# A change to a kernel

A Trainium2 kernel in Tile. Each change is traced through the code before it is run; then its result is given, and at the end why.

## The inputs

From the reference program:

~~~python
D_MODEL = 1024
BATCH = 1
SEQ = 512
DEPTH = 1
HEAD_DIM = 64
N_HEADS_FOX = 8
N_HEADS_DIL = 8
D_FOX = N_HEADS_FOX * HEAD_DIM
D_DIL = N_HEADS_DIL * HEAD_DIM
D_MIX = D_FOX + D_DIL
D_PROJ = 3 * D_FOX + 3 * D_DIL + N_HEADS_FOX
DIL_PATTERNS = ((128, 1), (512, 4), (2048, 16))
BLOCK = 128
ROPE_THETA = 10000.0
N_GROUPS = 4
EXPERTS_PER_GROUP = 8
N_EXPERTS = N_GROUPS * EXPERTS_PER_GROUP
TOP_K_INNER = 2
D_EXPERT = 512
EPS = 1e-6
NEG = -1e30
FORGET_BIAS_INIT = 3.0
kernel_name = "hymba_fox_dilated_hmoe_block"
_drawn_inputs = setup_inputs
def setup_inputs(seed: int = 0) -> dict:
    key = jax.random.key(seed)
    ks = jax.random.split(key, 20)
    f32 = jnp.float32
    def nrm(k, shape, scale):
        return jax.random.normal(k, shape, f32) * scale
    def gain(k, shape):
        return 1.0 + 0.02 * jax.random.normal(k, shape, f32)
    return {
        "x": jax.random.normal(ks[0], (BATCH, SEQ, D_MODEL), f32),
        "norm_mix": gain(ks[1], (DEPTH, D_MODEL)),
        "w_in": nrm(ks[2], (DEPTH, D_MODEL, D_PROJ), D_MODEL ** -0.5),
        "b_forget": FORGET_BIAS_INIT + 0.1 * jax.random.normal(ks[3], (DEPTH, N_HEADS_FOX), f32),
        "q_norm_fox": gain(ks[4], (DEPTH, HEAD_DIM)),
        "k_norm_fox": gain(ks[5], (DEPTH, HEAD_DIM)),
        "q_norm_dil": gain(ks[6], (DEPTH, HEAD_DIM)),
        "k_norm_dil": gain(ks[7], (DEPTH, HEAD_DIM)),
        "out_norm_fox": gain(ks[8], (DEPTH, D_FOX)),
        "out_norm_dil": gain(ks[9], (DEPTH, D_DIL)),
        "w_out": nrm(ks[10], (DEPTH, D_MIX, D_MODEL), D_MIX ** -0.5),
        "norm_ffn": gain(ks[11], (DEPTH, D_MODEL)),
        "w_router_group": nrm(ks[12], (DEPTH, D_MODEL, N_GROUPS), D_MODEL ** -0.5),
        "b_router_group": nrm(ks[13], (DEPTH, N_GROUPS), 0.01),
        "w_router_expert": nrm(ks[14], (DEPTH, N_GROUPS, D_MODEL, EXPERTS_PER_GROUP), D_MODEL ** -0.5),
        "b_router_expert": nrm(ks[15], (DEPTH, N_GROUPS, EXPERTS_PER_GROUP), 0.01),
        "w_gate": nrm(ks[16], (DEPTH, N_EXPERTS, D_MODEL, D_EXPERT), D_MODEL ** -0.5),
        "w_up": nrm(ks[17], (DEPTH, N_EXPERTS, D_MODEL, D_EXPERT), D_MODEL ** -0.5),
        "w_down": nrm(ks[18], (DEPTH, N_EXPERTS, D_EXPERT, D_MODEL), D_EXPERT ** -0.5),
    }
def setup_inputs(seed=0):
    import zlib
    import numpy as np
    out = dict(_drawn_inputs(seed))
    spreads = {}
    factors = {'q_norm_fox': 10.724,
     'k_norm_fox': 3.373,
     'q_norm_dil': 3.165,
     'k_norm_dil': 3.597,
     'out_norm_dil': 9.021,
     'b_router_group': 29.127,
     'b_router_expert': 25.109,
     'out_norm_fox': 7.506,
     'norm_ffn': 5.72}
    for name, (base, spread) in spreads.items():
        noise = np.random.default_rng([zlib.crc32(name.encode()), seed]).standard_normal(out[name].shape)
        drawn = base * np.exp(spread * noise) if base else spread * noise
        out[name] = __import__('jax').numpy.asarray(drawn.astype(out[name].dtype))
    for name, factor in factors.items():
        out[name] = (out[name] * factor).astype(out[name].dtype)
    return out
~~~

## The kernel

This version passes the check below. Parts that the changes do not touch are left out, as marked.

~~~python
import math
from contextlib import ExitStack
import numpy as np
import concourse.bass as bass
import concourse.tile as tile
from concourse import mybir
from concourse.masks import make_identity
F32 = mybir.dt.float32
F32R = mybir.dt.float32r
BF16 = mybir.dt.bfloat16
FP16 = mybir.dt.float16
I32 = mybir.dt.int32
AF = mybir.ActivationFunctionType
OP = mybir.AluOpType
AX = mybir.AxisListType
PSUM = bass.MemoryType.PSUM
# ... lines 17 to 19 left out
FIRST = SEQ[0]
# ... lines 21 to 23 left out
PRM = dict(
    lag=[11, 12, 9, 5, 2, 2, 2, 0],
    steps=[(16, "q"), (19, "s0"), (19, "n0"), (21, "s1"), (21, "t0"), (22, "s2"), (22, "n1"), (22, "n2"),
        (24, "s3"), (24, "t1"), (25, "n3"), (26, "t2"), (28, "t3"), (30, "v"), (38, "m")],
    steps2=[(16, "q"), (18, "s0"), (19, "n0"), (21, "s1"), (22, "t0"), (22, "s2"), (22, "n1"), (23, "s3"),
        (24, "t1"), (24, "n2"), (25, "n3"), (26, "t2"), (28, "t3"), (30, "v"), (31, "m")],
    steps3=[(16, "q"), (19, "s0"), (19, "n0"), (20, "s1"), (21, "s2"), (21, "t0"), (21, "s3"), (23, "n1"),
        (24, "n2"), (24, "t1"), (25, "n3"), (25, "t2"), (26, "t3"), (27, "v"), (31, "m")],
    sw=[6, 9, 13, 13],
    bl=[14, 25, 23, 25],
    fg=[31, 62, 82],
    wo=[[115, 118, 114, 115], [126, 131, 127, 135], [135, 141, 141, 144], [145, 145, 146, 145]],
    rv=[[4, 0, 0], [4, 0, 1], [4, 0, 2], [4, 0, 3], [5, 0, 0], [5, 0, 1], [5, 0, 2], [7, 0, 1]],
    g=[5, 10, 7, 12, 6, 1, 1],
# ... lines 38 to 47 stand in the diff
def block(ctx, tc, A, out):
    nc = tc.nc
    v, act, pool, pe = nc.vector, nc.scalar, nc.gpsimd, nc.tensor
    ctx.enter_context(tc.manual_schedule())
    def spool(name, side, bufs=1):
        return tc.tile_pool(name=name, bufs=bufs, side=side, reuse_waits="tile")
# ... lines 54 to 58 left out
    pj = ctx.enter_context(tc.tile_pool(name="pj", bufs=2, space=PSUM))
    psS = ctx.enter_context(tc.tile_pool(name="psS", bufs=2, space=PSUM))
    psT = ctx.enter_context(tc.tile_pool(name="psT", bufs=2, space=PSUM))
    psO = ctx.enter_context(tc.tile_pool(name="psO", bufs=1, space=PSUM))
    psM = ctx.enter_context(tc.tile_pool(name="psM", bufs=1, space=PSUM))
    def pt_tile():
        return psT.tile([128, 4, 128], F32, name="pt")
    def warm(n):
        t = pt_tile()
        for j in range(n):
            pe.transpose(t[:, j % 4, :], ident, ident)
    ident = cp.tile([128, 128], F32, name="ident")
    make_identity(nc, ident)
# ... lines 72 to 75 left out
    colx = ks[:, 76:84]
# ... lines 77 to 80 left out
    hx = cp.tile([128, 4, 1024], F32, name="hx")
    xr = A["x"][0].rearrange("(i p) d -> p i d", p=128)
    xT = A["xt"].rearrange("(k p) t -> p k t", p=128)
    dmask = ap.tile([128, 512], F32, name="dmask", tag="bias1", bufs=1)
    cmask = ap.tile([128, 128], F32, name="cmask", bufs=1)
    ut = ap.tile([128, 512], F32, name="ut", tag="z", bufs=6)
    rope_t = ap.tile([128, 2, 2, 4, 64], F32, name="rope_t", tag="bias3", bufs=1)
    def bcast(a, n=128):
        return bass.AP(tensor=a.tensor, offset=a.offset, ap=[[0, n]] + list(a.ap))
    X = {}
# ... lines 91 to 98 left out
    def split_piece(p, j):
        n = ncol(p)
        at = SPLIT_AT[state["w"] % 6 if p != FIRST else 6 + j]
        return [t[:, a:a + 2 * n].rearrange("p (a c) -> p a c", a=2) for t, a in at]
    SPLIT_AT = [((wsu, 0), (wsu, 768)), ((wsu, 1536), (wsu, 2304)), ((wsa, 0), (wsa, 768)), ((wsa, 1536), (wsa, 2304)),
# ... lines 104 to 108 left out
    def load_w(p, parts=(0, 1, 2, 3), cut=(0, 2)):
# ... lines 110 to 113 left out
        for j in parts:
# ... lines 115 to 117 left out
            for lo, hi in zip(cut, cut[1:]):
                nc.sync.dma_start(w[j][:, lo:hi], src[:, lo:hi])
                yield
    def split_w(p, j, a=0, b=2):
# ... lines 122 to 125 left out
        raw, (hi, lo) = RW[p, j], W[p][j]
        act.activation(hi[:, a:b], raw[:, a:b], AF.Copy)
        v.tensor_sub(lo[:, a:b], raw[:, a:b], hi[:, a:b])
# ... lines 129 to 134 left out
    def load_xt(j):
        if j < 3:
            XR[j] = ap.tile([128, 2, 512], F32, name="xraw", tag=("PT0", "PT1", "bias3")[j], bufs=1)
        else:
            XR[j] = qkb[:, 1].rearrange("p (a b) d -> p a (b d)", a=2)
        cut = (0, 1, 2) if j == 0 else (0, 2)
        for lo, hi in zip(cut, cut[1:]):
            nc.sync.dma_start(XR[j][:, lo:hi], xT[:, 2 * j + lo:2 * j + hi, :])
            yield
    def split_x(j, cs=(0, 1)):
        if not X:
            X["h"] = ex.tile([128, 8, 512], F32R, name="xh")
            X["l"] = ex.tile([128, 8, 512], F32R, name="xl")
        xh, xl = X["h"], X["l"]
        for c in cs:
            k = 2 * j + c
            g = colv[:, k:k + 1]
            act.activation(xh[:, k, :], XR[j][:, c, :], AF.Copy, scale=g)
            v.scalar_tensor_tensor(xl[:, k, :], XR[j][:, c, :], g, xh[:, k, :], op0=OP.mult, op1=OP.subtract)
    def x_stat(i):
        scr = ap.tile([128, 1024], F32, name="scr", tag=("PT0", "PT1")[i % 2], bufs=1)
        act.activation(scr, hx[:, i, :], AF.Square, scale=1.0 / 32.0, accum_out=ms[:, i:i + 1])
    def x_rstd():
        pool.tensor_scalar(epsr, ms, EPS, None, op0=OP.add)
        pool.tensor_tensor(r_x, epsr, mhalf[:, 0:4], op=OP.pow)
        pool.tensor_scalar(epsr, epsr, EPS, None, op0=OP.mult)
    def load_rope():
        r = []
        for s in range(2):
            cs = ap.tile([128, 512], F32, name="cs", tag="z", bufs=6)
            nc.sync.dma_start(cs[:, :256], A["kt"][:, 256 * s:256 * s + 256])
            r.append(cs)
        gt = ap.tile([128, 512], F32, name="gains", tag="z", bufs=6)
        nc.sync.dma_start(gt[:, :K_GAIN], A["gains"])
        return r + [gt[:, :K_GAIN].rearrange("p (a s d) -> p a s d", a=2, s=2)]
    def prep_rope(r):
        for s in range(2):
            for a in range(2):
                pool.tensor_mul(rope_t[:, a, s], r[s][:, :256].rearrange("p (i d) -> p i d", d=64),
                                r[2][:, a, s].unsqueeze(1).to_broadcast([128, 4, 64]))
        for s in range(2):
            pool.tensor_scalar(rope_t[:, 1, s], rope_t[:, 1, s], -0.125, None, op0=OP.mult)
# ... lines 177 to 180 left out
    qkb = ex.tile([128, 2, 4, 256], F32, name="qkb")
    qks = ex.tile([128, 4, 512], F32R, name="qks")
# ... lines 183 to 185 left out
    def ip_mm(p, i, ks_):
        n = ncol(p)
        xh, xl = X["h"], X["l"]
# ... lines 189 to 195 left out
    def ip_half(p, i, half, mid):
        if half == 0 and (p, i) not in PJ:
            PJ[p, i] = pj.tile([128, 512], F32, name="pjt")
        ip_mm(p, i, range(4 * half, 4 * half + 2))
        mid()
        ip_mm(p, i, range(4 * half + 2, 4 * half + 4))
# ... lines 202 to 205 left out
    def ip_evac(p, i):
# ... lines 207 to 210 left out
        sq = ap.tile([128, 256], F32, name="sq", bufs=1)
# ... lines 212 to 239 left out
    def tr_qk(p):
        QT[p] = []
        for a in range(2):
# ... lines 243 to 245 left out
            hi, lo = (qks[:, 2 * a + x] for x in range(2))
# ... lines 247 to 256 left out
    def forget():
# ... lines 258 to 261 left out
        act.activation(e, a, AF.Exp, scale=-1.0)
# ... lines 263 to 276 left out
        v.scalar_tensor_tensor(b, b, -2.0, a, op0=OP.mult, op1=OP.add)
        yield
    def forget2():
# ... lines 280 to 282 left out
        csb = ap.tile([8, 512], F32, name="csb", tag="z", bufs=6)
# ... lines 284 to 286 left out
    def bias_load(p, i):
        n = 128 * (i + 1)
        b = ap.tile([128, 2, n], F32, name=f"bias{i}", bufs=(2, 1, 1, 1)[i])
        BI[p, i] = b
        nc.sync.dma_start(b, bcast(cscr[2 * p:2 * p + 2, :n]))
        pool.tensor_add(b[:, :, n - 128:n], b[:, :, n - 128:n], cmask.unsqueeze(1).to_broadcast([128, 2, 128]))
    Z, PT, SQ = {}, {}, {}
    rg = cp.tile([128, 2, 4], F32, name="rg")
    MH, ML = {}, {}
    for p in range(8):
        if p == 0:
            mhl = [ex.tile([128, 2, 4, 2, 128], F32R, name=f"mhl0{c}") for c in "ab"]
        elif p == 4:
            mhl = [ex.tile([128, 4, 4, 2, 128], F32R, name="mhl1")]
        MH[p], ML[p] = ([t[:, :, p % 4, j] for t in mhl] for j in range(2))
    def s_mm(p, i):
# ... lines 303 to 305 left out
        for h in range(2):
            d = slice(64 * h, 64 * h + 64)
            t = slice(128 * i, 128 * i + 128)
            for q, k in ((qh, kh), (qh, kl), (ql, kh)):
                pe.matmul(pss[h][:, :n], q[d, t], k[d, :n], start=(k is kh and q is qh), stop=(q is ql))
        sm = ap.tile([128, 3, 2], F32, name="sm", bufs=6)
        for h in range(2):
            z = ap.tile([128, 512], F32, name="z", bufs=6)
            bias = BI[p, i][:, h, :] if p < 4 else dmask[:, 384 - 128 * i:512]
            nm, l = sm[:, 0, h:h + 1], sm[:, 1, h:h + 1]
            v.tensor_tensor_reduce(out=z[:, :n], in0=pss[h][:, :n], in1=bias, scale=1.0, scalar=3e38,
                                   op0=OP.add, op1=OP.min, accum_out=nm)
            act.activation(z[:, :n], z[:, :n], AF.Exp, bias=nm, scale=-1.0, accum_out=l)
            Z[p, i, h] = (z, sm)
    def norm(p, i):
# ... lines 321 to 323 left out
        for h in range(2):
            z = Z[p, i, h][0]
            v.tensor_scalar(z[:, :n], z[:, :n], sm[:, 2, h:h + 1], None, op0=OP.mult)
    def p_tr(p, i):
        if i == 0:
            PT[p] = [ap.tile([128, 4, 512], F32, name=f"PT{h}", bufs=1) for h in range(2)]
        for h in range(2):
            t = pt_tile()
            z = Z.pop((p, i, h))[0]
            for j in range(i + 1):
                pe.transpose(t[:, j, :], z[:, 128 * j:128 * j + 128], ident)
            v.tensor_copy(PT[p][h][:, :i + 1, 128 * i:128 * i + 128], t[:, :i + 1, :])
    def pv(p):
# ... lines 337 to 344 left out
        for j, (hi, lo) in enumerate(zip(MH[p], ML[p])):
            ot = o4[:, m * j:m * j + m]
            act.activation(hi, ot, AF.Copy, scale=g)
            v.scalar_tensor_tensor(lo, ot, g, hi, op0=OP.mult, op1=OP.subtract)
        if p % 4 == 0:
            SQ[p // 4] = ap.tile([128, 512], F32, name="osum", bufs=1)
            act.activation(SQ[p // 4], o, AF.Square)
        else:
            sq = ap.tile([128, 512], F32, name="osq", tag="z", bufs=6)
            act.activation(sq, o, AF.Square)
            pool.tensor_add(SQ[p // 4], SQ[p // 4], sq)
    def ssq_mm(p):
# ... lines 357 to 359 left out
        sq = SQ.pop(g)
        m = psM.tile([128, 512], F32, name="pm")
        for i in range(4):
            pe.matmul(m[:, i:i + 1], sq[:, 128 * i:128 * i + 128], ones1, start=True, stop=True)
        v.tensor_scalar(rg[:, g], m[:, :4], 1.0 / 512.0, EPS, op0=OP.mult, op1=OP.add)
# ... lines 365 to 368 left out
    ORAW = ((3072, 3584, 0, 512), (1024, 1536, 2048, 2560))
    OUTS = [[(t, at + 1024 * k, at + 1024 * k + 512) for k, (t, at) in enumerate(x)]
            for x in ([(wsu, 0)] * 4, [(wsa, 0)] * 4, [(wsb, 0)] * 2 + [(wsu, 0)] * 2, [(wsa, 0)] * 4)]
    def load_wo(s, k):
        g, n = OPS[s]
        at = ORAW[s % 2][k]
        nc.sync.dma_start(wr[:, at:at + 1024].rearrange("p (k d) -> p k d", k=2),
                       w_out[:, 4 * g + k:4 * g + k + 2, 512 * n:512 * n + 512])
    def split_wo(s, k):
        i, (t, h, l) = ORAW[s % 2][k], OUTS[s][k]
        raw, hi, lo = wr[:, i:i + 512], t[:, h:h + 512], t[:, l:l + 512]
        act.activation(hi, raw, AF.Copy)
        v.tensor_sub(lo, raw, hi)
        WO[s, k] = (hi, lo)
# ... lines 383 to 395 left out
    def op_ev(s, i, ps, cut=(0, 512)):
        g, n = OPS[s]
        for lo, hi in zip(cut, cut[1:]):
            ns = slice(512 * n + lo, 512 * n + hi)
            v.scalar_tensor_tensor(hx[:, i, ns], ps[:, lo:hi], rg[:, g, i:i + 1], hx[:, i, ns], op0=OP.mult, op1=OP.add)
    at = {}
    LAG = PRM["lag"]
    def put(h, f, *a, front=False):
        x = at.setdefault(h, [])
        x.insert(0 if front else len(x), (f, a))
    def do(h):
        for f, a in at.pop(h, []):
            f(*a)
    for s, p in enumerate(SEQ):
        b = 8 * s
        if s + 1 < 8:
            q = SEQ[s + 1]
            if s:
                for k in range(4):
                    put(2 * b + PRM["sw"][k], split_w, q, k, front=True)
            if s + 2 < 8:
                put(2 * b + 17, lambda q=SEQ[s + 2]: list(load_w(q)))
        b2 = 2 * b + LAG[s]
        for o, k in PRM["steps" if s < 4 else "steps2" if s < 7 else "steps3"]:
            f = dict(q=(tr_qk, p), v=(pv, p), m=(ssq_mm, p), s=(s_mm, p), n=(norm, p), t=(p_tr, p))[k[0]]
            put(b2 + o, *f, *(int(i) for i in k[1:]))
        if 0 <= p < 3:
            for i in range(4):
                put(b2 + PRM["bl"][i], bias_load, p + 1, i)
    fg = forget()
    for n in range(12):
# ... lines 427 to 433 stand in the diff
    def load_x():
        for n, w in (("h", (("w_gate", 3), ("w_up", 0))), ("l", (("w_up", 1), ("w_up", 2)))):
            n = "x" + n
            X[n] = ex.tile([128, 4096], F32, name="slot" + n, tag=n)
            for h in range(2):
                load_part(X[n], h, *w[h])
    def load_q(n, w, c):
        X[n] = ex.tile([128, 2048], F32, name="slot" + n, tag=n)
        load_part(X[n], 0, w, c)
    put(PRM["lx"], load_x)
    put(PRM["lq"][0], load_q, "qkb", "w_up", 3)
    put(PRM["lq"][1], load_q, "qks", "w_down", 0)
    for i in range(4):
        put(PRM["fg"][2], bias_load, 0, i)
    for g in range(4):
        for k in range(4):
            put(PRM["wo"][g][k], split_wo, g, k)
    for n, (g, k) in zip(PRM["lw"], [(g, k) for g in range(4) for k in (0, 2)]):
        put(n, load_wo, g, k)
    nc.sync.dma_start(ks, A["ks"])
    for j in range(4):
        for _ in zip(load_xt(j), load_w(FIRST, (j,), (0, 1, 2) if j == 0 else (0, 2))):
            pass
    warm(PRM["warm"][2])
    act.activation(kg, ones1, AF.Copy)
    CS = load_rope()
    for i in range(4):
        nc.sync.dma_start(hx[:, i, :], xr[:, i, :])
    for i in range(4):
        PJ[FIRST, i] = (pj if i < 2 else psS).tile([128, 512], F32, name="pjt" if i < 2 else "ps_s")
    for j in range(4):
# ... lines 465 to 469 left out
        list(load_w(SEQ[1], (j,)))
    load_tabs()
    v.tensor_mul(kg, colv[:, 24:25], colv[:, 25:26])
    v.tensor_scalar(kg, kg, -0.125, None, op0=OP.mult)
# ... lines 474 to 479 left out
    for j in range(4):
        split_w(SEQ[1], j)
        for i in PRM["fv"][j]:
# ... lines 483 to 485 left out
    fe = list(reversed(EB))
# ... lines 487 to 512 left out
    assert not at, at
    moe(ctx, tc, A, out, locals())
def moe(ctx, tc, A, out, G):
    nc = tc.nc
    v, act, pool, pe = nc.vector, nc.scalar, nc.gpsimd, nc.tensor
    hx, ident, mhalf, bcast, spool, pt_tile, warm, colv, colx, rb = (
# ... lines 519 to 551 stand in the diff
    nc.sync.dma_start(wrt, A["wrt"].rearrange("p (k e) -> p k e", e=36))
    pool.tensor_mul(wrt, wrt, colv[:, 8:16].unsqueeze(2).to_broadcast([128, 8, 36]))
    IMP = dict(allow_small_or_imprecise_dtypes=True)
# ... lines 555 to 561 stand in the diff
    pool.iota(pidx, pattern=[[0, 1]], base=0, channel_multiplier=1, **IMP)
    slt = me.tile([128, 128], BF16, name="slt")
    pool.tensor_scalar(slt, io, pidx, None, op0=OP.is_gt)
    one = me.tile([128, 128], BF16, name="one")
    pool.memset(one, 1.0)
# ... lines 567 to 577 stand in the diff
        sq = ms2[:, i]
        scr = me.tile([128, 512], F32, name="scr", tag="sg")
        for c in range(1 + n):
            m = 512 // (1 + n)
            at = 512 * n + m * c
            act.activation(scr[:, m * c:m * c + m], hx[:, i, at:at + m], AF.Square, scale=1.0 / 32.0,
                           accum_out=sq[:, n + c:n + c + 1])
        t = pt_tile()
        for k in range(4):
            pe.transpose(t[:, k, :], hx[:, i, 512 * n + 128 * k:512 * n + 128 * k + 128], ident)
        if n:
# ... lines 589 to 595 stand in the diff
    def route_logit(i, n, hT):
        pl = psM.tile([128, 512], F32, name="pm")
        for k in range(4):
            pe.matmul(pl[:, :36], hT[:, k, :], wrt[:, 4 * n + k, :], start=(k == 0), stop=(k == 3))
        if n == 0:
            v.tensor_copy(L[:, i, :], pl[:, :36])
            return
        r = ms2[:, i, 3:4]
        v.scalar_tensor_tensor(L[:, i, :], L[:, i, :], r, rb, op0=OP.mult, op1=OP.add)
        v.scalar_tensor_tensor(L[:, i, :], pl[:, :36], r, L[:, i, :], op0=OP.mult, op1=OP.add)
    def tmp(n, *shape, dt=F32, tag=None):
        return me.tile([128] + list(shape), dt, name=n, tag=tag or n)
    def bc(a, *shape):
        return a.to_broadcast([128] + list(shape))
    mg, fp = tmp("mg", 4, 1), tmp("fp", 4, 1)
    t4 = pen = tmp("t4", 4, 4)
    rt = me.tile([128, 4, 96], F32, name="rt", tag="ohs")
# ... lines 613 to 615 left out
    mb = tmp("mb", 4, 32, dt=BF16)
    def top2(i):
        zg, ze = L[:, i, 0:4], L[:, i, 4:36]
        r = fp[:, i]
        v.tensor_reduce(mg[:, i], zg, axis=AX.X, op=OP.max)
        yield
        v.scalar_tensor_tensor(t4[:, i], zg, mg[:, i], rev[:, :4], op0=OP.is_ge, op1=OP.mult)
        yield
        v.tensor_reduce(r, t4[:, i], axis=AX.X, op=OP.max)
        yield
        v.tensor_scalar(pen[:, i], rev[:, :4], r, -BIG, op0=OP.not_equal, op1=OP.mult)
        yield
        v.tensor_tensor(zm[:, i, :32].rearrange("p (g e) -> p g e", e=8), ze.rearrange("p (g e) -> p g e", e=8),
                        pen[:, i].unsqueeze(2).to_broadcast([128, 4, 8]), op=OP.add)
# ... lines 630 to 644 left out
    op_mm, op_ev, UNITS, pend = (G[k] for k in ("op_mm", "op_ev", "UNITS", "pend"))
# ... lines 646 to 653 left out
    code = tmp("code", 4, 32)
    PR = {}
    def ranks(tiles):
        pr = PR[tiles[0]] = psO.tile([128, 4, 128], F32, name="po")
        for i in tiles:
            for j in range(i + 1):
# ... lines 660 to 695 stand in the diff
        for i in range(4):
            for j in range(3):
                c = g3[:, j, i, 0:1]
                c = bass.AP(tensor=c.tensor, offset=c.offset, ap=[list(c.ap[0]), [2 + 2 * q, 2], [1, 2]])
                pe.matmul(p[:, 0:4], OHB[q][:, i, :], c, start=(i == 0 and j == 0), stop=(i == 3 and j == 2))
        ID[q] = me.tile([128, 3], F32, name="idf", bufs=3)
        v.tensor_copy(ID[q], p[:, 0:3])
        v.tensor_copy(ID[q][64:128, 2:3], p[64:128, 3:4])
    def x_first(ks, tiles):
# ... lines 705 to 716 stand in the diff
            x, t, g = XT[0][:, k, :], FT[k // 4][:, k % 4, :], colx[:, k:k + 1]
            if k % 2:
# ... lines 719 to 734 stand in the diff
        v.tensor_scalar(at, offs, ID[q][:, 1:2], None, op0=OP.add)
        v.tensor_tensor(OH[q][:, :512].rearrange("p (i t) -> p i t", t=128), at.unsqueeze(2).to_broadcast([128, 4, 128]),
                        io.unsqueeze(1).to_broadcast([128, 4, 128]), op=OP.is_equal)
    def early():
        G["st_wp"].close()
        nonlocal units
        sp = ctx.enter_context(spool("sp", "right"))
        r0 = sp.tile([128, 4096], F32, name="slotr0")
        r6 = ctx.enter_context(spool("sl2", "left")).tile([128, 2048], F32, name="slotr6")
        r5, r1 = (G["ex"].tile([128, 4096], F32, name="slot" + n, tag=n) for n in ("mhl1", "wr"))
        r4 = [G["ex"].tile([128, 2048], F32, name="slot" + n, tag=n) for n in ("mhl0a", "mhl0b")]
        G["m2_"] = ctx.enter_context(spool("m2", "right"))
# ... lines 747 to 754 stand in the diff
    route_u(*UNITS[8])
# ... lines 756 to 764 stand in the diff
        if u == 14:
# ... lines 766 to 774 stand in the diff
    FT = [x.tile([128, 4, 128], F32, name=n) for x, n in ((pj, "pjt"), (psS, "ps_s"))]
    run(gen[1:2])
    ranks([0, 1])
    code_of(0, 2)
    pick_a(0, 0, 2)
# ... lines 780 to 782 left out
    for t in FT:
        pe.matmul(t, zero, one.unsqueeze(1).to_broadcast([128, 4, 128]), start=True, stop=False)
    x_first(range(xr[0]), (0, 1))
    run(gen[2:3], PRM["g"][4])
    route_b()
    x_first(range(xr[0], 8), (0, 1))
    run(gen[2:], 9 - PRM["g"][4])
# ... lines 790 to 807 stand in the diff
        v.tensor_sub(t4, L[:, :, 0:4], bc(mg, 4, 4))
        v.tensor_sub(e12, m2, m1)
        v.tensor_sub(z, z, bc(m1, 4, 32))
        act.activation(t4, t4, AF.Exp)
        act.activation(e12, e12, AF.Exp)
        act.activation(z, z, AF.Exp)
        v.reduce_sum(sg_, t4, axis=AX.X)
        v.scalar_tensor_tensor(e12, e12, 1.0, sg_, op0=OP.add, op1=OP.mult)
# ... lines 816 to 819 left out
        v.tensor_copy(g3[:, 0], gr)
        v.tensor_sub(t, gr, g3[:, 0])
        v.tensor_copy(g3[:, 1], t)
        v.tensor_sub(g3[:, 2], t, g3[:, 1])
    def mm_in(q, u, fill=()):
        p = psS.tile([128, 512], F32, name="ps_s")
        for k in range(8):
            for e in range(2):
                pe.matmul(p[64 * e:64 * e + 64, :], XT[q][:, k, 64 * e:64 * e + 64], rows(q, u, e, k),
# ... lines 829 to 850 stand in the diff
        for n in ns:
            DN[q, n] = pj.tile([128, 512], F32, name="pjt")
        for k in range(4):
            for n in ns:
                for e in range(2):
                    pe.matmul(DN[q, n][64 * e:64 * e + 64, :], HT[q][:, k, 64 * e:64 * e + 64],
                              rows(q, 2, e, k)[:, 512 * n:512 * n + 512], start=(k == 0), stop=(k == 3))
            if 1 in ns and k % 2:
                load()
                load()
    def y_pair(q):
        return [me.tile([128, 512], F32R, name=f"y{c}", tag=f"y{c}") for c in "hl"]
    def ev_down(q, n):
        yh, yl = YH[q, n] = y_pair(q)
        p = DN.pop((q, n))
        g = ID[q][:, 2:3]
        act.activation(yh, p, AF.Copy, scale=g)
        v.scalar_tensor_tensor(yl, p, g, yh, op0=OP.mult, op1=OP.subtract)
    OV = {}
    def over_prep():
# ... lines 871 to 873 left out
        te, ca, cb = tmp("te", 32), tmp("ca", 32), tmp("cb", 32)
        v.tensor_scalar(te, p[:, :32], 64.0, None, op0=OP.is_gt)
        for j in range(1, 4):
            v.scalar_tensor_tensor(te, p[:, :32], 64.0 + 128.0 * j, te, op0=OP.is_gt, op1=OP.add)
        cur, nxt = te, ca
        for d in (1, 2, 4, 8, 16):
            pool.tensor_copy(nxt[:, :d], cur[:, :d])
            pool.tensor_add(nxt[:, d:], cur[:, d:], cur[:, :32 - d])
            cur, nxt = nxt, (cb if nxt is ca else ca)
        pool.tensor_sub(te, cur, te)
        c2 = me.tile([128, 4, 32], F32, name="c2", tag="L")
        pool.tensor_scalar(nxt, te, 128.0, -64.0, op0=OP.mult, op1=OP.add)
        pool.tensor_add(c2, code, nxt.unsqueeze(1).to_broadcast([128, 4, 32]))
        nt = me.tile([128, 1], I32, name="nt")
        pool.tensor_copy(nt, cur[:, 31:32])
        gi = tmp("gi", 1)
        pool.memset(gi, 0.0)
        OV.update(lo=te, hi=cur, scr=nxt, c2=c2, gi=gi, nt=nt)
    def over_loop():
        lo, hi, a, c2, gi = (OV[k] for k in ("lo", "hi", "scr", "c2", "gi"))
# ... lines 894 to 900 stand in the diff
            v.reduce_sum(ef, a, axis=AX.X)
            v.tensor_copy(ei, ef)
            e = nc.sync.value_load(ei[0:1, 0:1], min_val=0, max_val=31)
            W = []
            for j, w in enumerate((wg, wu, wd)):
                d, f = 4096 // w.shape[2] // 2, w.shape[2]
# ... lines 907 to 913 stand in the diff
            t1 = me.tile([128, 4, 32], F32, name="t1", tag="yh")
            eb = eo.unsqueeze(1).to_broadcast([128, 4, 32])
            v.tensor_mul(t1, c2, eb)
            v.reduce_sum(sel, t1, axis=AX.X)
# ... lines 918 to 934 stand in the diff
            gl = me.tile([128, 512], F32, name="sg")
            for u in range(2):
                p = psS.tile([128, 512], F32, name="ps_s")
# ... lines 938 to 946 stand in the diff
                p = pj.tile([128, 512], F32, name="pjt")
                yh, yl = YH[Q, n] = y_pair(Q)
                for k in range(4):
                    pe.matmul(p, HT[Q][:, k, :], W[2][k][:, 512 * n:512 * n + 512], start=(k == 0), stop=(k == 3))
                act.activation(yh, p, AF.Copy, scale=idf[:, 2:3])
                v.scalar_tensor_tensor(yl, p, idf[:, 2:3], yh, op0=OP.mult, op1=OP.subtract)
                for i in range(4):
                    comb(Q, n, i, True)
            v.tensor_scalar(gi, gi, 1.0, None, op0=OP.add)
    def comb(q, n, i, store=False):
        yh, yl = YH[q, n]
        ns = slice(512 * n, 512 * n + 512)
# ... lines 959 to 961 left out
            p = psO.tile([128, 512], F32, name="po") if i in (0, 2) else psM.tile([128, 512], F32, name="pm")
        oh = OH[q][:, 128 * i:128 * i + 128]
        pe.matmul(p, oh, yh, start=True, stop=False)
        pe.matmul(p, oh, yl, start=False, stop=True)
        v.tensor_add(hx[:, i, ns], hx[:, i, ns], p)
# ... lines 967 to 973 stand in the diff
                for e in range(2):
                    pe.matmul(p[64 * e:64 * e + 64, :hi - lo], HT[q][:, k, 64 * e:64 * e + 64],
                              rows(q, 2, e, k)[:, lo:hi], start=(k == 0), stop=(k == 3))
            return p
        yy = {}
        def ev(q, lo, hi, p):
# ... lines 980 to 986 stand in the diff
            v.scalar_tensor_tensor(y[1], p[:, :n], g, y[0], op0=OP.mult, op1=OP.subtract)
            return y
        y = ev(*seg[0], down(*seg[0]))
        for c, (q, lo, hi) in enumerate(seg):
            n, ns = hi - lo, slice(lo, hi)
            if c + 1 < len(seg):
                nxt = down(*seg[c + 1])
            os = []
            for j in range(2):
                o = psS.tile([128, 512], F32, name="ps_s") if j else psM.tile([128, 512], F32, name="pm")
                o = o[:, :2 * n].rearrange("p (i n) -> p i n", n=n)
                for i in range(2):
                    for x in y:
                        t = 256 * j + 128 * i
                        pe.matmul(o[:, i], OH[q][:, t:t + 128], x, start=(x is y[0]), stop=(x is y[1]))
                os.append(o)
            if c + 1 < len(seg):
# ... lines 1004 to 1045 stand in the diff
            combs(q, 0)
            ev_down(q, 1)
            if q == 1:
                over_prep()
    finish()
    over_loop()
def host(x, norm_mix, w_in, b_forget, q_norm_fox, k_norm_fox, q_norm_dil, k_norm_dil, out_norm_fox, out_norm_dil,
         w_out, norm_ffn, w_router_group, b_router_group, w_router_expert, b_router_expert, w_gate, w_up, w_down):
# ... lines 1054 to 1060 left out
    rope = rope.reshape(2, 4, 128, 64).transpose(2, 0, 1, 3).reshape(128, 512)
# ... lines 1062 to 1069 left out
    def cols(a):
        return a.reshape(-1, 128).T
    def rows(a):
        return np.broadcast_to(a.reshape(1, -1), (128, a.size))
    pad = np.zeros((128, 6), f)
    sw = [g[0][np.r_[0:64, 32:64, 0:32]] for g in (q_norm_dil, k_norm_dil)]
# ... lines 1076 to 1082 stand in the diff
        idx = [np.arange(b + 512 * t, b + 512 * t + 128) for t in range(3)]
        if j == 0:
            idx.append(np.arange(3072, 3080))
        wq.append(w_in[0][:, np.concatenate(idx)].reshape(8, 128, -1).transpose(1, 0, 2).reshape(128, -1))
    wr = np.concatenate([w_router_group[0], w_router_expert[0].transpose(1, 0, 2).reshape(1024, 32)], 1)
    return dict(x=ca(x), xt=ca(x[0].T), wq=ca(np.concatenate(wq, 1)), ks=ca(ks), kt=kt, gains=ca(np.concatenate([rows(sw[0]), rows(sw[1])], 1)),
                w_out=ca(w_out), norm_ffn=ca(norm_ffn), wrt=ca(wr.reshape(8, 128, 36).transpose(1, 0, 2).reshape(128, 288)),
                w_gate=ca(w_gate), w_up=ca(w_up), w_down=ca(w_down))
def kernel(**inputs):
# ... lines 1092 to 1096 left out
    A = {k: nc.dram_tensor(f"in_{k}_dram", a.shape, mybir.dt.from_np(a.dtype), kind="ExternalInput").ap()
         for k, a in arrays.items()}
    out = nc.dram_tensor("out_0_dram", (1, 512, 1024), F32, kind="ExternalOutput").ap()
# ... lines 1100 to 1103 left out
~~~

## The check

Each version is built for the chip and then run in the instruction-level simulator with its race detector on. The run must end, and the outputs must be finite and agree with the reference within bounds. A version can fail by a data race, a semaphore race, a deadlock, NaN or inf, wrong values, a read of memory that it has not written, or a refusal by the build. The simulator fills memory that was never written with NaN and refuses most reads of bytes that still belong to an earlier tile. Tile gives a tile its slot at its first write; tiles of one tag take their slots in the order in which the code first writes them, while other ready work may be reordered; a deadlock over slots is found when the kernel is built. The race detector takes semaphore waits and drains, with what follows from them, as order. Queue order serves between TensorE's matmuls and transposes, except in the row-tile case below; on another engine it does not order a compute instruction's write after an earlier compute instruction's read, whatever the distance. It also counts as data races, when nothing orders them, two engines on one PSUM bank and 32-partition quadrant, reads included; two matmuls from different row tiles of one tiling mode into one bank and quadrant; and two Pool instructions in which different Q7 cores both read or both write the same 16 partitions, the cores being counted from each operand's start partition. A wait on an engine's compute instruction covers its earlier compute instructions. Most reads of SBUF or PSUM bytes last written under another tensor's name are refused, padding included.

## Change 1, to the kernel above

~~~diff
--- before.py
+++ after.py
@@ -38,10 +38,9 @@
     warm=[1, 9, 16],
     xr=[3, 4, 0],
     lw=[96, 109, 111, 111, 119, 116, 133, 137],
-    cut=[[256, 512, 768], [256, 512, 768, 896]],
+    cut=[256, 512, 768, 896],
     lx=133,
     fv=[[0, 1], [2], [3], []],
-    sh=[14, 13],
     iq=1,
     lq=[127, 134],
 )
@@ -427,7 +426,7 @@
         put(PRM["fg"][0] + 2 * n, next, fg, None)
     put(PRM["fg"][1], forget2)
     def part_of(w, c):
-        return w[0][c % 2].rearrange("(p k) f -> p (k f)", p=128)[:, 2048 * (c // 2):2048 * (c // 2) + 2048]
+        return w[0][c % 2].rearrange("(h p k) f -> h p (k f)", h=2, p=128)[c // 2]
     def load_part(t, h, w, c):
         nc.sync.dma_start(t[:, 2048 * h:2048 * h + 2048], part_of(A[w], c))
     put(113, lambda: [load_part(slot_x, h, "w_gate", h) for h in range(2)])
@@ -519,33 +518,32 @@
         G[k] for k in ("hx", "ident", "mhalf", "bcast", "spool", "pt_tile", "warm", "colv", "colx", "rb"))
     pj, psS, psT, psO, psM, split_wo, OPS = (G[k] for k in ("pj", "psS", "psT", "psO", "psM", "split_wo", "OPS"))
     out = out[0]
-    NS = 21
+    NS = 22
     NP = 16
+    GONE = 1000
     G["st_ap"].close()
     me = ctx.enter_context(spool("me", "left"))
     wg, wu, wd = A["w_gate"][0], A["w_up"][0], A["w_down"][0]
     state = dict(n=0)
-    MO = [(q, u) for q in range(NP - 2) for u in range(3)] + [(q, u) for q in (NP - 2, NP - 1) for u in range(2)]
-    MO += [(NP - 2, 2), (NP - 1, 2)]
+    MO = [(q, u) for q in range(NP) for u in range(3)]
     AT = {x: m for m, x in enumerate(MO)}
-    CUT = {NP - 2 + j: [0] + PRM["cut"][j] + [1024] for j in range(2)}
+    CUT = [0] + PRM["cut"] + [1024]
     def place(m, c):
         n = 4 * m + c
-        return G["spare"] if n == 2 else units[(n - (n > 2)) % NS]
+        return units[n % NS]
     def src(m, c):
         q, u = MO[m]
-        return (wg, wu, wd)[u][2 * q + c % 2].rearrange("(p k) f -> p (k f)", p=128)[:, 2048 * (c // 2):2048 * (c // 2) + 2048]
+        return (wg, wu, wd)[u][2 * q + c % 2].rearrange("(h p k) f -> h p (k f)", h=2, p=128)[c // 2]
     def rows(q, u, e, k):
         f, n = (1024, 2) if u == 2 else (512, 4)
         return place(AT[q, u], 2 * (k // n) + e)[:, f * (k % n):f * (k % n) + f]
     def load():
         m, c = divmod(state["n"], 4)
         state["n"] += 1
-        if m < 3 * NP - 2:
+        if m < 3 * NP - 1:
             nc.sync.dma_start(place(m, c), src(m, c))
         elif m < 3 * NP and c == 3:
-            cut = CUT[MO[m][0]]
-            for lo, hi in zip(cut, cut[1:]):
+            for lo, hi in zip(CUT, CUT[1:]):
                 for k in range(4):
                     nc.sync.dma_start(*(t.rearrange("p (k f) -> p k f", k=2)[:, :, lo:hi] for t in (place(m, k), src(m, k))))
     wrt = me.tile([128, 8, 36], F32, name="wrt", tag="ohn")
@@ -555,7 +553,7 @@
     io = me.tile([128, 128], F32, name="io")
     pool.iota(io, pattern=[[1, 128]], base=1, channel_multiplier=0, **IMP)
     offs = me.tile([128, 4], F32, name="offs")
-    pool.iota(offs, pattern=[[-128, 4]], base=0, channel_multiplier=0, **IMP)
+    pool.iota(offs, pattern=[[-128, 4]], base=GONE + 1, channel_multiplier=0, **IMP)
     rev = me.tile([128, 32], F32, name="rev")
     pool.iota(rev, pattern=[[-1, 32]], base=32, channel_multiplier=0, **IMP)
     pidx = me.tile([128, 1], F32, name="pidx")
@@ -567,11 +565,11 @@
     zero = me.tile([128, 128], BF16, name="zero")
     pool.memset(zero, 0.0)
     sl = ctx.enter_context(spool("sl", "left"))
-    H = [sl.tile([128, 2, 2, 8, 128], FP16, name="ha"), None]
-    G["spare"] = sl.tile([128, 2048], F32, name="slots", tag="hb")
+    xg = sl.tile([128, 1024], F32, name="xg")
+    pool.memset(xg, 0.0)
+    spare = sl.tile([128, 2048], F32, name="slots")
+    hd = nc.dram_tensor("h_scratch", (512, 1024), F32).ap()
     lslots = [sl.tile([128, 4096], F32, name=f"slot{j}") for j in range(1)]
-    rbig, colg = (me.tile([128, n], F32, name=c) for c, n in (("rbig", 4), ("colg", 8)))
-    pool.tensor_scalar(colg, colx, 1.0 / 1024.0, None, op0=OP.mult)
     L = me.tile([128, 4, 36], F32, name="L")
     ms2 = me.tile([128, 4, 4], F32, name="ms2")
     def route_half(i, n):
@@ -589,7 +587,7 @@
             pool.tensor_tensor(sq[:, 0:1], sq[:, 0:1], sq[:, 1:2], op=OP.add)
             pool.tensor_scalar(sq[:, 2:3], sq[:, 2:3], sq[:, 0:1], EPS, op0=OP.add, op1=OP.add)
             pool.tensor_tensor(sq[:, 3:4], sq[:, 2:3], mhalf[:, 0:1], op=OP.pow)
-            pool.tensor_scalar(rbig[:, i:i + 1], sq[:, 3:4], 1024.0, None, op0=OP.mult)
+            nc.sync.dma_start(hd[128 * i:128 * i + 128], hx[:, i, :])
         hT = me.tile([128, 4, 128], F32, name="hT", tag=("yh", "yl")[n])
         act.activation(hT, t, AF.Copy)
         return hT
@@ -660,36 +658,23 @@
                 pe.matmul(pr[:, i, :32], slt if j == i else one, mb[:, j, :], start=(j == 0), stop=(j == i))
     def code_of(a, b):
         v.tensor_mul(code[:, a:b], mb[:, a:b], PR.pop(a)[:, a:b, :32])
-    OHN, OHH, OHB = {}, {}, {}
-    def pick_a(q, a=0, b=4, oh=OHH):
+    OHN, OHB = {}, {}
+    def pick_a(q, a=0, b=4):
+        oh = OHB if q else OHN
         if q not in oh:
-            oh[q] = me.tile([128, 4, 128], FP16 if oh is OHH else F32, name="ohh" if oh is OHH else "ohn")
+            oh[q] = me.tile([128, 4, 128], BF16, name="ohb", bufs=2) if q else me.tile([128, 4, 128], F32, name="ohn")
         v.tensor_tensor(oh[q][:, a:b].rearrange("p i (e s) -> p i e s", e=2),
                         code[:, a:b, 2 * q:2 * q + 2].unsqueeze(3).to_broadcast([128, b - a, 2, 64]),
                         io[:, :64].unsqueeze(1).unsqueeze(1).to_broadcast([128, b - a, 2, 64]), op=OP.is_equal)
-    def pick_h(q):
-        OHB[q] = me.tile([128, 4, 128], BF16, name="ohb")
-        if q:
-            act.activation(OHB[q], OHH[q], AF.Copy)
-        else:
-            act.activation(OHB[q][:, :2], OHH[q][:, :2], AF.Copy)
-            act.activation(OHB[q][:, 2:], OHN[q][:, 2:], AF.Copy)
+    def pick_h():
+        OHB[0] = me.tile([128, 4, 128], BF16, name="ohb", bufs=2)
+        act.activation(OHB[0], OHN[0], AF.Copy)
     XT = {}
     gr, g3 = tmp("gr", 4, 34), tmp("g3", 3, 4, 34, dt=BF16)
     gt = gr[:, :, 2:34]
-    pool.memset(gr[:, 0:2, 0:1], 1.0 / 1024.0)
-    pool.iota(gr[:, :, 1], pattern=[[128, 4]], base=1, channel_multiplier=1, **IMP)
-    def half(i, c):
-        return H[i // 2][:, c, i % 2]
-    def split_h(i, parts=(0, 1)):
-        if i == 2:
-            H[1] = sl.tile([128, 2, 2, 8, 128], FP16, name="hb", tag="hb")
-        h = hx[:, i, :].rearrange("p (c k) -> p k c", k=8)
-        hi, lo = (half(i, c) for c in range(2))
-        if 0 in parts:
-            act.activation(hi, h, AF.Copy, scale=rbig[:, i:i + 1])
-        if 1 in parts:
-            v.scalar_tensor_tensor(lo, h, rbig[:, i:i + 1], hi, op0=OP.mult, op1=OP.subtract)
+    pool.iota(gr[:, :, 1], pattern=[[128, 4]], base=-GONE, channel_multiplier=1, **IMP)
+    def part(h, k):
+        return h[:, 512 * (k // 4):512 * (k // 4) + 512].rearrange("p (c k) -> p k c", k=4)[:, k % 4]
     ID, GT, OH, HT, YH = {}, {}, {}, {}, {}
     def pick_g(q):
         p = psM.tile([128, 512], F32, name="pm")
@@ -705,12 +690,7 @@
         for k in ks:
             o = FT[k // 4][:, k % 4, :]
             for i in tiles:
-                if i < 2:
-                    for c in range(2):
-                        pe.matmul(o, half(i, c)[:, k, :], OHH[0][:, i, :], start=False, stop=False)
-                else:
-                    pe.matmul(o, hx[:, i, :].rearrange("p (c k) -> p k c", k=8)[:, k], OHN[0][:, i, :],
-                              start=False, stop=(k % 4 == 3 and i == 3))
+                pe.matmul(o, part(hx[:, i, :], k), OHN[0][:, i, :], start=False, stop=(k % 4 == 3 and i == 3))
     def x_first_ev():
         XT[0] = G["m2_"].tile([128, 8, 128], F32, name="xT")
         for k in range(8):
@@ -719,16 +699,20 @@
                 act.activation(x, t, AF.Copy, scale=g)
             else:
                 v.tensor_scalar(x, t, g, None, op0=OP.mult)
+    def rows_in(q):
+        at = me.tile([128, 1], F32, name="rat")
+        ix = me.tile([128, 1], I32, name="rix")
+        pool.tensor_scalar(at, ID[q][:, 1:2], float(GONE), None, op0=OP.add)
+        pool.tensor_copy(ix, at)
+        pool.indirect_dma_start(xg[:, :], None, hd[:, :], bass.IndirectOffsetOnAxis(ap=ix[:, :1], axis=0),
+                                bounds_check=511, oob_is_err=False)
     def x_rows(q, g):
         p = (psM.tile([128, 4, 128], F32, name="pm") if g else psO.tile([128, 4, 128], F32, name="po"))
         for k in range(4):
-            for i in range(4):
-                for c in range(2):
-                    pe.matmul(p[:, k, :], half(i, c)[:, 4 * g + k, :], OHH[q][:, i, :],
-                              start=(i == 0 and c == 0), stop=(i == 3 and c == 1))
+            pe.transpose(p[:, k, :], part(xg, 4 * g + k), ident)
         if g == 0:
             XT[q] = G["m2_"].tile([128, 8, 128], F32, name="xT")
-        v.tensor_mul(XT[q][:, 4 * g:4 * g + 4, :], p, colg[:, 4 * g:4 * g + 4].unsqueeze(2).to_broadcast([128, 4, 128]))
+        v.tensor_mul(XT[q][:, 4 * g:4 * g + 4, :], p, colx[:, 4 * g:4 * g + 4].unsqueeze(2).to_broadcast([128, 4, 128]))
     def oh_s(q):
         OH[q] = G["m2_"].tile([128, 1024], F32R, name="ohs", tag="xT") if q == NP - 1 else me.tile([128, 512], F32R, name="ohs")
         at = tmp("at", 4)
@@ -747,8 +731,8 @@
         sp = ctx.enter_context(spool("sp2", "right"))
         r7 = [sp.tile([128, 2048], F32, name=f"slotr7{c}") for c in "ab"]
         units = [t[:, 2048 * h:2048 * h + 2048] for t in [G["slot_x"], G["X"]["xh"], G["X"]["xl"]] + lslots + [r5, r1, r0] for h in range(2)]
-        units = units[:6] + [G["X"]["qkb"], G["X"]["qks"]] + units[6:12] + r4[:1] + units[12:] + [r6] + r4[1:] + r7
-        for n in [2] + list(range(9, NS + 1)):
+        units = units[:2] + [spare] + units[2:6] + [G["X"]["qkb"], G["X"]["qks"]] + units[6:12] + r4[:1] + units[12:] + [r6] + r4[1:] + r7
+        for n in [2] + list(range(9, NS)):
             state["n"] = n
             load()
     units = []
@@ -756,9 +740,6 @@
     for u in range(10, 16):
         y = pend.pop(0)
         op_ev(*y)
-        for i in range(2):
-            if u == PRM["sh"][i] + 1:
-                split_h(i, (1,))
         pend.append(op_mm(*UNITS[u], {1: [route_b] * len(due_b), 2: [lambda: route_u(*y[:2])]}))
         if u in (12, 13):
             run(gen[:1], PRM["g"][u - 12])
@@ -766,9 +747,6 @@
             run(gen[:1])
         if u in (14, 15):
             run(gen[1:2], PRM["g"][u - 12])
-        for i in range(2):
-            if u == PRM["sh"][i]:
-                split_h(i, (0,))
     xr = PRM["xr"]
     y = pend.pop(0)
     op_ev(*y, cut=(0, 256, 512))
@@ -790,18 +768,18 @@
     ranks([2])
     run(gen[3:], PRM["g"][5])
     code_of(2, 3)
-    pick_a(0, 2, 3, OHN)
-    pool.tensor_copy(gr[:, 2:4, 0:1], ms2[:, 2:4, 3:4])
+    pick_a(0, 2, 3)
+    pool.tensor_copy(gr[:, :, 0:1], ms2[:, :, 3:4])
     x_first(range(xr[1]), (2,))
     run(gen[3:])
     ranks([3])
     x_first(range(xr[1], 8), (2,))
     warm(xr[2])
     code_of(3, 4)
-    pick_a(0, 3, 4, OHN)
+    pick_a(0, 3, 4)
     x_first(range(8), (3,))
     x_first_ev()
-    pick_h(0)
+    pick_h()
     def gates():
         sg_, e12 = tmp("sg_", 4, 1), tmp("e12", 4, 1)
         z = zm[:, :, :32]
@@ -829,22 +807,19 @@
                           start=(k == 0), stop=(k == 7))
             if k % 4 == 3:
                 load()
-                if q or u or k < 7:
-                    load()
+                load()
             for j in range(k * len(fill) // 8, (k + 1) * len(fill) // 8):
                 fill[j]()
         if u == 0:
             GT[q] = me.tile([128, 512], F32, name="sg")
-            act.activation(GT[q], p, AF.Silu, scale=1.0 if q else ID[q][:, 0:1])
-        elif q:
-            v.tensor_mul(GT[q], GT[q], p)
+            act.activation(GT[q], p, AF.Silu, scale=ID[q][:, 0:1])
         else:
             v.scalar_tensor_tensor(GT[q], p, ID[q][:, 0:1], GT[q], op0=OP.mult, op1=OP.mult)
     def h_t(q):
         t = pt_tile()
         for k in range(4):
-            pe.transpose(t[:, k, :], GT[q].rearrange("p (c k) -> p k c", k=4)[:, k], ident)
-        HT[q] = me.tile([128, 4, 128], F32, name="hTt", tag="ohn" if q == NP - 2 else "sg")
+            pe.transpose(t[:, k, :], GT[q][:, 256 * (k // 2):256 * (k // 2) + 256].rearrange("p (c k) -> p k c", k=2)[:, k % 2], ident)
+        HT[q] = me.tile([128, 4, 128], F32, name="hTt", tag="sg")
         act.activation(HT[q], t, AF.Copy)
     DN = {}
     def mm_down(q, ns):
@@ -894,7 +869,7 @@
         trips = nc.values_load(OV["nt"][0:1, 0:1], min_val=0, max_val=15,
                                skip_runtime_bounds_check_because="no more than 15 experts can have over 64 of the 1024 choices, and the rows beyond the first 64 fill no more than 15 blocks of 128")
         ef, ei = tmp("ef", 1), me.tile([128, 1], I32, name="ei")
-        eo, ctg, sel = tmp("eo", 32), tmp("ctg", 4, 2), tmp("sel", 4, 1)
+        eo, ctg, sel = tmp("eo", 32), tmp("ctg", 4, 3), tmp("sel", 4, 1)
         Q = NP
         with tc.For_i(0, trips, 1):
             v.tensor_scalar(a, hi, gi, None, op0=OP.is_le)
@@ -907,7 +882,7 @@
                 t = [units[2 * j + h].rearrange("p (k f) -> p k f", f=f) for h in range(2)]
                 W.append([x[:, k] for x in t for k in range(d)])
                 for h in range(2):
-                    nc.sync.dma_start(t[h], w[bass.ds(e, 1)].rearrange("o (p k) f -> p (o k) f", p=128)[:, d * h:d * h + d])
+                    nc.sync.dma_start(t[h], w[bass.ds(e, 1)].rearrange("o (h p k) f -> h p (o k) f", h=2, p=128)[h])
             v.tensor_scalar(eo, lo, gi, None, op0=OP.is_le)
             v.tensor_sub(eo, eo, a)
             big = me.tile([128, 4, 128], F32, name="big", tag="sg")
@@ -918,17 +893,16 @@
             v.tensor_scalar(a[:, 0:1], gi, -128.0, None, op0=OP.mult)
             v.tensor_add(sel, sel, a[:, 0:1].unsqueeze(1).to_broadcast([128, 4, 1]))
             v.tensor_mul(t1, gt, eb)
-            v.reduce_sum(ctg[:, :, 1:2], t1, axis=AX.X)
-            v.tensor_copy(ctg[:, :, 0:1], gr[:, :, 1:2])
+            v.reduce_sum(ctg[:, :, 2:3], t1, axis=AX.X)
+            v.tensor_copy(ctg[:, :, 0:2], gr[:, :, 0:2])
             v.tensor_tensor(big, bc(sel, 4, 128), io.unsqueeze(1).to_broadcast([128, 4, 128]), op=OP.is_equal)
             p = psM.tile([128, 512], F32, name="pm")
             for i in range(4):
-                pe.matmul(p[:, :2], big[:, i, :], ctg[:, i, :], start=(i == 0), stop=(i == 3))
+                pe.matmul(p[:, :3], big[:, i, :], ctg[:, i, :], start=(i == 0), stop=(i == 3))
             idf = me.tile([128, 3], F32, name="idf", bufs=3)
-            v.tensor_copy(idf[:, 1:3], p[:, 0:2])
+            v.tensor_copy(idf, p[:, 0:3])
             ID[Q] = idf
-            OHH[Q] = me.tile([128, 4, 128], FP16, name="ohh")
-            act.activation(OHH[Q], big, AF.Copy)
+            rows_in(Q)
             x_rows(Q, 0)
             x_rows(Q, 1)
             oh_s(Q)
@@ -938,9 +912,9 @@
                 for k in range(8):
                     pe.matmul(p, XT[Q][:, k, :], W[u][k], start=(k == 0), stop=(k == 7))
                 if u == 0:
-                    act.activation(gl, p, AF.Silu)
+                    act.activation(gl, p, AF.Silu, scale=idf[:, 0:1])
                 else:
-                    v.tensor_mul(gl, gl, p)
+                    v.scalar_tensor_tensor(gl, p, idf[:, 0:1], gl, op0=OP.mult, op1=OP.mult)
             GT[Q] = gl
             h_t(Q)
             for n in range(2):
@@ -967,7 +941,7 @@
         if store:
             nc.sync.dma_start(out[128 * i:128 * i + 128, ns], hx[:, i, ns])
     def finish():
-        seg = [(q, lo, hi) for q in (NP - 2, NP - 1) for lo, hi in zip(CUT[q], CUT[q][1:])]
+        seg = [(NP - 1, lo, hi) for lo, hi in zip(CUT, CUT[1:])]
         def down(q, lo, hi):
             p = pj.tile([128, 512], F32, name="pjt")
             for k in range(4):
@@ -980,7 +954,7 @@
             n = hi - lo
             if lo in (0, 512):
                 yy["at"] = lo
-                yy["t"] = y_pair(q) if lo == 0 or q < NP - 1 else [me.tile([128, 512], F32R, name="yt", tag="ohn"), OH[q][:, 512:]]
+                yy["t"] = y_pair(q) if lo == 0 else [me.tile([128, 512], F32R, name="yt", tag="ohn"), OH[q][:, 512:]]
             y = [t[:, lo - yy["at"]:hi - yy["at"]] for t in yy["t"]]
             g = ID[q][:, 2:3]
             act.activation(y[0], p[:, :n], AF.Copy, scale=g)
@@ -1004,42 +978,39 @@
                 y = ev(*seg[c + 1], nxt)
             for j, o in enumerate(os):
                 v.tensor_add(hx[:, 2 * j:2 * j + 2, ns], hx[:, 2 * j:2 * j + 2, ns], o)
-                if q == NP - 1:
-                    nc.sync.dma_start(out[256 * j:256 * j + 256, ns].rearrange("(i p) n -> p i n", p=128),
-                                      hx[:, 2 * j:2 * j + 2, ns])
+                nc.sync.dma_start(out[256 * j:256 * j + 256, ns].rearrange("(i p) n -> p i n", p=128),
+                                  hx[:, 2 * j:2 * j + 2, ns])
     gates()
     def combs(q, n):
         for i in range(4):
             comb(q, n, i)
+    def pick(q):
+        pick_g(q)
+        if q:
+            rows_in(q)
+    pick_a(1)
     for q in range(NP):
-        fill = []
-        if q == 0:
-            fill = [lambda: None, lambda: pick_g(0), lambda: pick_h(1)]
-        elif q == 1:
-            fill = [lambda: None, lambda: combs(0, 0), lambda: ev_down(0, 1)]
-        if q < NP - 1:
-            pick_a(q + 1)
-            if q:
-                pick_h(q + 1)
-        mm_in(q, 0, fill)
-        if q == 0:
-            split_h(2)
-            split_h(3)
+        mm_in(q, 0, [lambda: None, lambda: pick(0), lambda: pick(1)] if q == 0 else
+              [lambda: None, lambda: combs(0, 0), lambda: ev_down(0, 1)] if q == 1 else [])
+        if q + 2 < NP:
+            pick_a(q + 2)
         mm_in(q, 1)
-        if q < NP - 1:
-            pick_g(q + 1)
-        if 0 < q < NP - 1:
+        if q + 2 < NP:
+            pick_g(q + 2)
+        if q:
             combs(q - 1, 1)
-        if q < NP - 1:
+        if q + 1 < NP:
             x_rows(q + 1, 0)
         h_t(q)
-        if q < NP - 1:
+        if q + 1 < NP:
             x_rows(q + 1, 1)
+        if q + 2 < NP:
+            rows_in(q + 2)
         oh_s(q)
         if q == 0:
             mm_down(q, (0, 1))
             ev_down(q, 0)
-        elif q < NP - 2:
+        elif q + 1 < NP:
             mm_down(q, (0,))
             ev_down(q, 0)
             mm_down(q, (1,))
@@ -1076,7 +1047,7 @@
     ks = np.concatenate([cols(norm_mix[0]), cols(norm_ffn[0]), cols(out_norm_fox[0]), cols(out_norm_dil[0]),
                          cols(np.tile(q_norm_fox[0], 2)), cols(np.tile(k_norm_fox[0], 2)), pad,
                          rows(b_forget[0]), rows(b_router_group[0]),
-                         rows(b_router_expert[0]), norm_ffn[0].reshape(128, 8)], 1)
+                         rows(b_router_expert[0]), norm_ffn[0].reshape(2, 128, 4).transpose(1, 0, 2).reshape(128, 8)], 1)
     wq = []
     for j, p in enumerate(SEQ):
         b = (0 if p < 4 else 1536) + 128 * (p % 4)
~~~

### Trace

1. Hunks in order.
 - `PRM`: `cut` becomes one list, `sh` goes.
 - `part_of`, `src`: a weight half is now rows `(h p k)`.
 - `NS` 22, `MO` plain, one `CUT`, `place` without the spare exception, `load` thresholds.
 - `offs` base `GONE + 1`.
 - `sl` pool: `ha`, `hb`, `rbig` and `colg` go; `xg`, `spare` and DRAM `hd` come.
 - `route_half`: DMA of `hx[:, i, :]` to `hd`.
 - `pick_a`: `OHN` for q = 0, otherwise `OHB` (bf16, bufs=2); `pick_h` only for 0.
 - `gr` offsets; `part`.
 - `x_first` reads `OHN[0]` for all token tiles; `rows_in`; `x_rows` by PE transpose.
 - `units` order; the `split_h` calls go.
 - `pick_a(0, 2, 3)` and `pick_a(0, 3, 4)` without `OHN`; `gr` column 0 copied for all tiles.
 - `mm_in`, `h_t`, `over_loop`, `finish` and the main loop follow the new order; `host` reorders the `norm_ffn` columns.

2. Weight layout. For `w_gate` (1024 rows), `(h p k)` gives row 512h + 4p + k. `rows` takes place `2*(k//4)+e`, column block `k%4`, so chunk k holds rows 512(k//4) + 4p + k%4. `part` takes column 512(k//4) + 4c + k%4, the same. The host line `reshape(2, 128, 4).transpose(1, 0, 2)` puts `norm_ffn[512h+4p+k]` at `colx[p, 4h+k]`. For `w_down` (512 rows), row 256h + 2p + k matches `h_t`'s slices of 256 with k=2. All agree.

3. Units. The halves list has 14 entries. The new list has 2 + 1 + 4 + 2 + 6 + 1 + 2 + 1 + 1 + 2 = 22, equal to `NS`. Preloads: `w_gate` parts 0 and 1 in `slot_x`, 3 in xh, `w_up` 0 in xh, 1 and 2 in xl, 3 in qkb, `w_down` 0 in qks. These are n = 0, 1, 3 to 8, and `spare` is unit 2, loaded by `[2]`. `range(9, 22)` loads units 9 to 21 and leaves `state["n"]` at 22.

4. Can a load overwrite a part that is still to be read? At q=0, u=0, k=3, n = 22 and 23 go to units 0 and 1, whose last reads are the k=3 matmuls just issued. k=7 frees units 2 and 3. `mm_down(0, (0, 1))` at k=1 loads n = 30 and 31 into units 8 and 9, whose rows k=0 and 1 have been read. At q=7, k=3 of u=0, n = 106 and 107 replace 84 and 85, the parts just read. At q=14, k=3 of u=0, n = 190 and 191 arrive; n=191 is m=47, c=3, so all four parts of (15, 2) are loaded in cuts, into the units of n = 166 to 169, all consumed. The order holds.

5. Token numbers. `gr[:, :, 1]` is token - 1000. `rows_in` adds 1000, so an empty row gives 1000, above `bounds_check=511`, and is skipped; `xg` was memset, so it holds finite bytes. `oh_s`: 1001 - 128i + token - 1000 is token + 1 - 128i, matched to `io` (1 to 128). An empty row gives 617 or more and matches nothing. Integers up to 1000 survive the bf16 split in `g3`.

6. Scaling. `x_rows` now holds raw h times `norm_ffn`, and `ID[q][:, 0:1]` is r from `ms2[:, :, 3:4]`. Gate uses it as the activation scale and up as the scalar. `over_loop` carries r as `ctg` column 0. Consistent.

7. `ID` has bufs=3. `pick_g(q + 2)` comes after `combs(0, 0)` and `ev_down(0, 1)` for q=1, so ID[0] is finished when ID[3] is written. At q=7, ID[9] replaces ID[6], last read in `ev_down(6, 1)`. `OHB`, bufs=2: `pick_a(2)` follows the fills that read OHB[0] and OHB[1]. Both close.

8. `hd`: `route_half(i, 1)` writes each 128-row block from a sync DMA, and `rows_in` reads it by a Pool DMA later in program order. All 512 rows are written before the first `rows_in` at `pick(1)`. The Trainium skill states that only a completion semaphore orders DMAs; here the dependence on the DRAM tensor supplies it.

9. Tag `"ohn"`. `wrt = me.tile([128, 8, 36], F32, name="wrt", tag="ohn")` and `me.tile([128, 4, 128], F32, name="ohn")`, whose tag defaults to its name, share one slot: `me` comes from `spool` with `bufs=1`, and neither tile passes `bufs`. When is `OHN[0]` first written, and is `wrt` finished then? Before the change, `pick_a(0, 0, 2)` wrote `OHH`, in tag `ohh`; `OHN` was first written in `pick_a(0, 2, 3, OHN)`, after `route_b()` and `ranks([2])`. Now `oh = OHB if q else OHN` sends `pick_a(0, 0, 2)` to `OHN`, moving the slot's takeover up to just after `code_of(0, 2)`.

10. Reads of `wrt` after that point. `route_logit` is its printed reader: `pe.matmul(pl[:, :36], hT[:, k, :], wrt[:, 4 * n + k, :], ...)`. After `pick_a(0, 0, 2)` the code runs `x_first(range(xr[0]), (0, 1))` with xr[0]=3, then `run(gen[2:3], ...)`, then `route_b()`, then `run(gen[2:], ...)`, which first advances tile 3's `top2`. The body of `route_b` is left out. But `top2(3)` reads `L[:, 3]`, and `L` is written only in `route_logit`; tile 3's generator is held back until after this `route_b()`. So the last logits, and with them a read of `wrt`, fall there.

11. Follow it. VectorE's `is_equal` for `OHN[0][:, 0:2]` needs the slot, so it must wait until `wrt` is released, that is, until the matmuls of that `route_b()` are done. PE meets the `x_first` matmuls for k=0, 1, 2 first, and these read `OHN[0][:, i, :]` for i = 0 and 1. `manual_schedule` makes PE issue its matmuls in code order, so `route_b`'s matmul cannot pass them. `x_first` waits for VectorE, VectorE for the release of `wrt`, the release for `route_b` behind `x_first`. That closes a cycle. `manual_schedule` keeps code order, and no other slot exists under the tag.

12. Could the moved write belong to another place? `pick_a(0, 2, 3)` and `pick_a(0, 3, 4)` reuse the existing tile, so the first write is certainly the early one. `ohs` and `rt` sharing is untouched.

13. Remaining places. `finish` takes tag `"ohn"` for `yt` after `pick_h` has read `OHN`, and `OH[15]` has 1024 columns for its second half. The `sl` pool loses 8 KiB of `ha` and `hb` became `spare` at the same 8 KiB, with 4 KiB of `xg` added, so space shrinks there. `x_rows` writes 2 KiB in one bank by fp32 transposes. None fails.

14. Weighing. The slot cycle on `ohn` does not depend on timing and is met in building, before any value is compared. The doubt is only the unseen body of `route_b`. The forecast is a deadlock over the slot shared by `wrt` and `OHN[0]`.

Verdict before the run: it deadlocks (chance of passing: 12 in 100).

### Result

The version deadlocked.

~~~text
DeadlockException: Deadlock detected!
Tile ohn_3203 (needed by I-3204, InstTensorTensor from kernel.py::666) is waiting for a slot of tag 'ohn' (without tag= or offset=, a tile's tag is its name) of pool 'me' (bufs=1); all of that tag's slots are held by wrt_2940.
If the tiles on a line above must be live at the same time, raise bufs= for their tag or give some of them another tag.
  line 1071, in kernel: with tile.TileContext(nc) as tc, ExitStack() as ctx:
~~~

## Trying a fix

Steps 9 to 11 found it: wrt_2940 holds the sole slot of 'ohn' in 'me', ohn_3203 waits for it, and I-3204 is the early `is_equal` of `pick_a(0, 0, 2)`. Dropping `tag="ohn"` from `wrt` gives the router weights their own slot, so they can outlive that write.

~~~diff
--- before.py
+++ after.py
@@ -547,5 +547,5 @@
                 for k in range(4):
                     nc.sync.dma_start(*(t.rearrange("p (k f) -> p k f", k=2)[:, :, lo:hi] for t in (place(m, k), src(m, k))))
-    wrt = me.tile([128, 8, 36], F32, name="wrt", tag="ohn")
+    wrt = me.tile([128, 8, 36], F32, name="wrt")
     nc.sync.dma_start(wrt, A["wrt"].rearrange("p (k e) -> p k e", e=36))
     pool.tensor_mul(wrt, wrt, colv[:, 8:16].unsqueeze(2).to_broadcast([128, 8, 36]))
~~~

`OHN[0]` no longer needs the last router matmul to finish, so the cycle opens. `wrt` costs 1152 bytes per partition, while `sl` shrank by 4096 and the lost `ohh` pays for the second `ohb`, so space should suffice. A later deadlock, or an unordered access to `hd`, could have been hidden behind this one; the printed order of the remaining slots closes. Chance of passing: 85 in 100.

The patched version passed the check.

The run confirms that a slot of its own for `wrt` ends the deadlock and that the rest of the change passes the check; it does not identify the last reader of `wrt`, and the patched version was not run on a chip. The patch cures the fault for the check without adding order. It gives up 1152 bytes per partition of sharing and no part of the change. `yt` can go on sharing `ohn`.

## Why change 1 failed

The deciding rule stands in the code: `spool` gives `me` one slot for each tag whose tiles pass no `bufs` of their own (`def spool(name, side, bufs=1)`), so the next tile of such a tag waits for every use of the one before it. Before the change, `pick_a(0, 0, 2)` wrote `OHH`, under tag `ohh`, and `OHN` was first written only by `pick_a(0, 2, 3, OHN)`, after the printed `route_b()` and `ranks([2])`.

On a chip. The build stops while the instructions are being ordered, so no program exists and nothing reaches a chip.

The trace in hindsight. Step 9 decided it, by finding that `pick_a(0, 0, 2)` now takes over the slot of `wrt`; step 11 followed this to the cycle. Step 1 errs on one point: `rbig` and `colg` were tiles of the pool `me`, not of `sl`; no later step rests on it. Recounted and found right: 22 units, 617 as the smallest empty-row value, and n = 166 to 169 as the earlier loads whose units the last part loads take over. Step 10 rests on the left-out body of `route_b` and on `gen`, also unprinted; the message names the holder of the slot but not its pending reader, so that reader is only likely. Step 8 takes it that a dependence through `hd` orders the DMAs, and step 11 takes the meaning of `manual_schedule` on trust. The patched version keeps the code of steps 2 to 8, so the doubts there are settled for the check.

To carry over. When a change makes the first write of a tile come earlier, and other tiles hold all the slots of its tag, check that every remaining use of the tile whose slot it takes can finish without that write. A use that is queued behind a consumer of the new tile cannot.
